# A change to a kernel

A Trainium2 kernel in Tile. Each change is traced through the code before it is run; then its result is given, and at the end why.

## The inputs

From the reference program:

~~~python
D_MODEL = 1024
BATCH = 1
SEQ = 256
DEPTH = 1
F32 = jnp.float32
MEM_LEN = 256
DIFF_HEADS = 8
DIFF_HEAD_DIM = 64
DIFF_V_DIM = 2 * DIFF_HEAD_DIM
ROPE_THETA = 500000.0
ROT_DIM = DIFF_HEAD_DIM // 4
Q_BLOCK = 128
GDN_HEADS = 8
GDN_HEAD_DIM = 128
CONV_WIDTH = 4
CHUNK = 64
MEM_HEADS = 4
MEM_HEAD_DIM = D_MODEL // MEM_HEADS
N_EXPERTS = 32
TOP_K = 4
EXPERT_FF = D_MODEL
SWIGLU_LIMIT = 7.0
SWIGLU_ALPHA = 1.702
EXPERT_BLOCK = 128
DEEPNORM_ALPHA = (2 * DEPTH) ** 0.25
DEEPNORM_BETA = (8 * DEPTH) ** -0.25
DIFF_QK_W = DIFF_HEADS * 2 * DIFF_HEAD_DIM
DIFF_V_W = DIFF_HEADS * DIFF_V_DIM
GDN_W = GDN_HEADS * GDN_HEAD_DIM
IN_SPLITS = (DIFF_QK_W, DIFF_QK_W, DIFF_V_W, GDN_W, GDN_W, GDN_W, GDN_W,
             GDN_HEADS, GDN_HEADS, D_MODEL, D_MODEL)
IN_PROJ_W = 3 * DIFF_QK_W + 4 * GDN_W + 2 * GDN_HEADS + 2 * D_MODEL
kernel_name = "hybrid_diffattn_gdn_moe_deepnorm"
~~~

The reference program's inputs, by name, type and shape:

~~~text
x: float32 [1, 256, 1024]
mem: float32 [1, 256, 1024]
positions: int32 [1, 256]
w_in: float32 [1, 1024, 9232]
diff_lambda_q1: float32 [1, 64]
diff_lambda_k1: float32 [1, 64]
diff_lambda_q2: float32 [1, 64]
diff_lambda_k2: float32 [1, 64]
diff_subln_g: float32 [1, 128]
w_diff_o: float32 [1, 1024, 1024]
gdn_conv_w: float32 [1, 4, 3072]
gdn_A_log: float32 [1, 8]
gdn_dt_bias: float32 [1, 8]
gdn_norm_g: float32 [1, 128]
w_gdn_o: float32 [1, 1024, 1024]
w_mix_o: float32 [1, 1024, 1024]
ln1_g: float32 [1, 1024]
ln1_b: float32 [1, 1024]
w_cq: float32 [1, 1024, 1024]
w_ck: float32 [1, 1024, 1024]
w_cv: float32 [1, 1024, 1024]
w_co: float32 [1, 1024, 1024]
ln2_g: float32 [1, 1024]
ln2_b: float32 [1, 1024]
w_router: float32 [1, 1024, 32]
b_router: float32 [1, 32]
w_exp_in: float32 [1, 32, 1024, 2048]
b_exp_in: float32 [1, 32, 2048]
w_exp_out: float32 [1, 32, 1024, 1024]
b_exp_out: float32 [1, 32, 1024]
ln3_g: float32 [1, 1024]
ln3_b: float32 [1, 1024]
~~~

## The kernel

This version passes the check below. Parts that the changes do not touch are left out, as marked.

~~~python
import math
from contextlib import ExitStack
import numpy as np
import concourse.bacc as bacc
import concourse.bass as bass
import concourse.tile as tile
from concourse import mybir
from concourse.bass_utils import run_bass_kernel_spmd
from concourse.masks import make_identity
from concourse._compat import with_exitstack
F32 = mybir.dt.float32
F32R = mybir.dt.float32r
BF16 = mybir.dt.bfloat16
I32 = mybir.dt.int32
U32 = mybir.dt.uint32
AF = mybir.ActivationFunctionType
OP = mybir.AluOpType
AX = mybir.AxisListType
P = 128
D = 1024
T = 256
NT = T // P
KT = D // P
E = 32
CAP = 64
HD = 8
NB = (2, 3, 3)
NRING = (3, 3, 3)
NG = 2
NS = 2
PX = 17
ALPHA = 2.0 ** 0.25
LAMBDA_INIT = 0.8 - 0.6 * math.exp(0.0)
NEG = -1.0e30
BIG = 3.0e38
ROPE_THETA = 500000.0
ROT = 16
DQ, DK, DV, GQ, GK, GV, GZ, GB, GA, GTA, GTB = (
    0, 1024, 2048, 3072, 4096, 5120, 6144, 7168, 7176, 7184, 8208)
@with_exitstack
def layer_kernel(ctx, tc, a, out, dbg=None):
    nc = tc.nc
    dbg = dbg or {}
    def probe(name, src):
        if name in dbg:
            nc.sync.dma_start(dbg[name], src)
    PSUM = bass.MemoryType.PSUM
    left, right = ExitStack(), ExitStack()
    def pool(stack, name, bufs=1, side="left"):
        return stack.enter_context(tc.tile_pool(name=name, bufs=bufs, side=side, reuse_waits="tile"))
    stP = ExitStack()
    pg = stP.enter_context(tc.tile_pool(name="pg", bufs=NB[0], space=PSUM, reuse_waits="tile"))
    pj = stP.enter_context(tc.tile_pool(name="pj", bufs=NB[1], space=PSUM, reuse_waits="tile"))
    pp = stP.enter_context(tc.tile_pool(name="pp", bufs=NB[2], space=PSUM, reuse_waits="tile"))
    keep = pool(ctx, "keep")
    ring = pool(ctx, "ring", bufs=NRING[0])
    def gbank(name):
        return pg.tile([P, 512], F32, tag="pg", name=name)
    def jbank(name):
        return pj.tile([P, 512], F32, tag="pj", name=name)
    def bank(name):
        return pp.tile([P, 512], F32, tag="pp", name=name)
    def v4(ps):
        return ps.rearrange("p (u c) -> p u c", u=4)
    def v2(ps, n=2):
        return ps.rearrange("p (u c) -> p u c", u=2)
# ... lines 67 to 75 left out
    def wchunk(view, name, parts=1):
        w = ring.tile([P, 8, 512], F32, tag="ring", name=name)
        n = 512 // parts
        for c in range(0, 512, n):
            nc.sync.dma_start(w[:, :, c:c + n], view[:, :, c:c + n])
        return w
    def sq(name, half):
        return a[name][0].rearrange("(k p) n -> p k n", p=P)[:, :, half * 512:half * 512 + 512]
    def split_load(dst, src, name):
        h, l = dst
        raw = ring.tile([P, KT, T], F32, tag="ring", name=name + "raw")
# ... lines 87 to 96 left out
    def hl_tile(p, tag, name):
        t = p.tile([P, 2, 8, T], F32R, tag=tag, name=name)
        return t[:, 0], t[:, 1]
    feat = wk.tile([P, 8 * 16 + 96 + 2], F32, name="feat")
    convw = feat[:, 128:224].rearrange("p (b w) -> p b w", w=4)
    gng, slg = feat[:, 224:225], feat[:, 225:226]
    rows = tp.tile([P, 16 + 256], F32, tag="u", name="rows")
    alog, dtb = rows[:, 0:8], rows[:, 8:16]
    lamv = rows[:, 16:272].rearrange("p (i d) -> p i d", i=4)
    posi = wk.tile([P, NT], I32, name="posi")
# ... lines 107 to 111 left out
    upper = wk.tile([P, P], F32, name="upper")
    nc.sync.dma_start(upper, a["masks"][:, 0:P])
    msk = mk.tile([P, 2 * P + 7 * 32], F32, name="msk")
    nc.sync.dma_start(msk, a["masks"][:, P:])
    ident = keep.tile([P, P], F32, name="ident")
    make_identity(nc, ident)
    iota_s = keep.tile([P, CAP], F32, name="iota_s")
    nc.gpsimd.iota(iota_s, pattern=[[1, CAP]], base=1, channel_multiplier=0,
                   allow_small_or_imprecise_dtypes=True)
    lgx = wk.tile([P, NT, E + 4], F32, name="lgx")
    m8 = wk.tile([P, NT, 8], F32, name="m8")
    Mk = wk.tile([P, NT, E], BF16, name="Mk")
    rest = wk.tile([P, NT, E + 4], F32, name="rest")
    nm = wk.tile([P, NT], F32, name="nm")
    s4 = keep.tile([P, NT], F32, name="s4")
    ones = wk.tile([P, P], F32, name="ones")
    nc.gpsimd.memset(ones, 1.0)
    def rsqrt(p, v, n, tag, steps=3):
        h = p.tile([P, n], I32, tag=tag + "h", name=tag + "h")
        nc.vector.tensor_scalar(h, v.bitcast(I32), 1, None, op0=OP.arith_shift_right)
        s = p.tile([P, n], I32, tag=tag + "s", name=tag + "s")
        nc.vector.tensor_scalar(s, h, -1.0, float(0x5F3759DF), op0=OP.mult, op1=OP.add)
        y = s.bitcast(F32)
        t = p.tile([P, n], F32, tag=tag + "t", name=tag + "t")
        r = p.tile([P, n], F32, tag=tag + "r", name=tag + "r")
        for _ in range(steps):
# ... lines 138 to 142 left out
    def rsqrt_cols(p, v, n, tag, steps=3, between=None):
        h = p.tile([P, n], I32, tag=tag + "h", name=tag + "h")
        nc.vector.tensor_scalar(h, v.bitcast(I32), 1, None, op0=OP.arith_shift_right)
        s = p.tile([P, n], I32, tag=tag + "s", name=tag + "s")
        nc.vector.tensor_scalar(s, h, -1.0, float(0x5F3759DF), op0=OP.mult, op1=OP.add)
        nh = p.tile([P, n], F32, tag=tag + "v", name=tag + "v")
        nc.vector.tensor_scalar(nh, v, -0.5, None, op0=OP.mult)
        y = s.bitcast(F32)
        t = p.tile([P, n], F32, tag=tag + "t", name=tag + "t")
        r = p.tile([P, n], F32, tag=tag + "r", name=tag + "r")
# ... lines 153 to 167 left out
    abT = tp.tile([P, T], F32, tag="th", name="abT")
# ... lines 169 to 172 left out
    ab = wk.tile([P, NT, 16], F32, name="ab")
# ... lines 174 to 176 left out
    def split(raw, shape, name):
        h = hl.tile(shape, F32R, tag="wh", name=name + "h")
        l = hl.tile(shape, F32R, tag="wl", name=name + "l")
        nc.scalar.activation(h, raw, AF.Copy)
        nc.vector.tensor_tensor(l, raw, h, op=OP.subtract)
        return h, l
    def proj_fm(ps, src, w, cb, name):
        nk = KT // 2
        for q in range(2):
            h, l = split(w[:, q * nk:(q + 1) * nk, cb * P:(cb + 1) * P], [P, nk, P], f"{name}{cb}_{q}")
            for kk in range(nk):
                k = q * nk + kk
                nc.tensor.matmul(ps, h[:, kk, :], src[0][:, k, :], start=k == 0, stop=False)
                nc.tensor.matmul(ps, h[:, kk, :], src[1][:, k, :], start=False, stop=False)
                nc.tensor.matmul(ps, l[:, kk, :], src[0][:, k, :], start=False, stop=k == KT - 1)
# ... lines 192 to 195 left out
        def products(t, k, h, l):
            ts, ps = slice(t * P, (t + 1) * P), pss[t][:, :n]
            nc.tensor.matmul(ps, src[0][:, k, ts], h, start=k == 0, stop=False)
            nc.tensor.matmul(ps, src[0][:, k, ts], l, start=False, stop=False)
            nc.tensor.matmul(ps, src[1][:, k, ts], h, start=False, stop=k == KT - 1)
# ... lines 201 to 214 left out
    def fm_chunk(src, view, name, half, done):
        w = wchunk(view, f"w_{name}{half}")
        def part(pr):
            ps = jbank(f"ps_{name}{half}{pr}")
            for j in range(2):
                proj_fm(ps[:, j * T:(j + 1) * T], src, w, pr * 2 + j, f"w{name}{half}")
            j0 = half * 4 + pr * 2
            done(slice(j0, j0 + 2), v2(ps))
        return [lambda: part(0), lambda: part(1)]
    def fm_pairs(src, view, name, done):
        for half in range(2):
            for part in fm_chunk(src, view(half), name, half, done):
                part()
    def gate_chunk(c):
        i, half = c // 2, c % 2
        return fm_chunk(xT, w_in[14 + c], f"gt{i}", half, lambda js, ps: nc.scalar.activation(
            gates[i][:, js, :], ps, AF.Tanh, scale=0.5))
    goT = hl_tile(A0, "goT", "goT")
    gates = [A0.tile([P, 8, T], F32, tag=f"gate{i}", name=f"gate{i}") for i in range(2)]
# ... lines 234 to 236 left out
    def split_evac(dst, hs, ts, ps, scale, name):
        h, l = dst[0][:, hs, ts], dst[1][:, hs, ts]
        nc.scalar.activation(h, ps, AF.Copy, scale=scale)
        nc.vector.scalar_tensor_tensor(l, ps, scale, h, op0=OP.mult, op1=OP.subtract)
    B32 = [slice(32 * b, 32 * b + 32) for b in range(4)]
    def cmask(i):
        return msk[:, None, 2 * P + 32 * i:2 * P + 32 * i + 32].to_broadcast([P, 4, 32])
    def c4(ps):
        return ps[:, 0:128].rearrange("p (u c) -> p u c", u=4)
    def turn(dst, src):
        nc.vector.transpose(dst.rearrange("p u c -> p (u c)"), src.rearrange("p u c -> p (u c)"))
    def diag(ps, l, r):
        for u in range(4):
            for b in range(4):
                nc.tensor.matmul(ps[B32[b], u * 32:u * 32 + 32], l[B32[b], u, :], r[B32[b], u, :],
                                 start=True, stop=True, tile_position=(32 * b, 32 * b))
    units = [(hl_, c) for hl_ in range(2) for c in range(2)]
    marks = []
    def gdn_proj(g, extra=()):
        res = []
        ws = [ws0.pop() if ws0 else wchunk(w_in[2 * g], f"w_g{g}0"), wchunk(w_in[2 * g + 1], f"w_g{g}1")]
        for i in range(3):
            dst = gp.tile([P, 2, T], F32, tag="qkv"[i] + "T", bufs=2, name=f"{'qkv'[i]}T{g}")
            u = tp.tile([P, 2, T], F32, tag="u", name=f"u{g}{i}")
# ... lines 261 to 272 left out
            th = tp.tile([P, 2, T], F32, tag="th", name=f"th{g}{i}")
# ... lines 274 to 278 left out
        zs = gp.tile([P, NT, 2 * P], F32, tag="zs", bufs=2, name=f"zs{g}")
# ... lines 280 to 285 left out
    def gdn_chain(g, QT, KTt, VT, zs):
        H = [2 * g, 2 * g + 1]
        Hs = slice(2 * g, 2 * g + 2)
        ps_n = gbank(f"ps_n{g}")
        for i, src in enumerate((QT, KTt)):
            s2 = tp.tile([P, 2, T], F32, tag="th", name=f"s2_{i}{g}")
# ... lines 292 to 296 left out
        sn = gp.tile([P, 4, P], F32, tag="vw", name=f"sn{g}").rearrange("p u c -> p (u c)")[:, 0:T]
# ... lines 298 to 301 left out
        ss = gp.tile([P, 2, NT, 2], F32, tag="ss", name=f"ss{g}")
# ... lines 303 to 309 left out
        bk = gp.tile([P, NT, 2], F32, tag="bk", name=f"bk{g}")
        nc.vector.tensor_tensor(bk, beta[:, :, Hs], rk, op=OP.mult)
        bk2 = gp.tile([P, NT, 2], F32, tag="bk2", name=f"bk2{g}")
        nc.vector.tensor_tensor(bk2, bk, rk, op=OP.mult)
        nbkg = gp.tile([P, 2], F32, tag="nbkg", name=f"nbkg{g}")
# ... lines 315 to 321 left out
        qkT = gp.tile([P, 4, P], F32, tag="qkT", name=f"qkT{g}")
# ... lines 323 to 328 left out
        L = gp.tile([P, 4, P], F32, tag="L", name=f"L{g}")
# ... lines 330 to 337 left out
        Lc, Rc, Tc = (gp.tile([P, 4, 32], F32, tag=n, name=f"{n}{g}") for n in ("Lc", "Rc", "Tc"))
# ... lines 339 to 348 left out
        R = gp.tile([P, 4, P], F32, tag="R", name=f"R{g}")
# ... lines 350 to 353 left out
        kx = gp.tile([P, 4, P], F32, tag="kx", name=f"kx{g}")
# ... lines 355 to 360 left out
        vb = gp.tile([P, 4, P], F32, tag="vb", name=f"vb{g}")
# ... lines 362 to 369 left out
        for n in range(4):
            p1 = gbank(f"p1_{g}_{n}")
            diag(p1, Lc, Rc)
            W = gp.tile([P, 4, 32], F32, tag="W", name=f"W{g}_{n}")
# ... lines 374 to 385 left out
        W = gp.tile([P, 4, 32], F32, tag="W", name=f"W{g}_4")
# ... lines 387 to 400 left out
        T6 = gp.tile([P, 4, 64], F32, tag="T6", name=f"T6{g}")[0:64]
# ... lines 402 to 404 left out
        W6 = gp.tile([P, 4, 64], F32, tag="W6", name=f"W6{g}")[0:64]
# ... lines 406 to 410 left out
        go = gp.tile([P, NT, 2, P], F32, tag="go", name=f"go{g}")
# ... lines 412 to 417 left out
        vw = gp.tile([P, 4, P], F32, tag="vw", name=f"vw{g}")
# ... lines 419 to 425 left out
        S = gp.tile([P, 2, P], F32, tag="T6", name=f"S{g}")
# ... lines 427 to 436 left out
        v1 = gp.tile([P, 2, P], F32, tag="W6", name=f"v1{g}")
# ... lines 438 to 446 left out
        gss = gp.tile([P, NT, 2], F32, tag="gss", name=f"gss{g}")
        for c in range(NT):
            for hh in range(2):
                j = tp.tile([P, P], F32, tag="same", bufs=1, name=f"gj{g}{c}{hh}")
                nc.scalar.activation(j, go[:, c, hh, :], AF.Square, accum_out=gss[:, c, hh:hh + 1])
        rq2 = gp.tile([P, NT, 2], F32, tag="rq2", name=f"rq2{g}")
# ... lines 453 to 456 left out
        gsc = gp.tile([P, NT, 2], F32, tag="gsc", name=f"gsc{g}")
# ... lines 458 to 467 left out
    def diff_v(g2):
        w = wchunk(w_in[12 + g2], f"w_dv{g2}")
        dv = dp.tile([P, NT, 512], F32, tag="dv", bufs=1, name=f"dv{g2}")
        pss = proj_tm(xT, w, 0, 512, f"dv{g2}")
        for t in range(NT):
            nc.scalar.activation(dv[:, t], pss[t], AF.Copy)
        return dv
    def diff_qk(g):
        w = wchunk(w_in[8 + g], f"w_d{g}")
        dT = dp.tile([P, 4, T], F32, tag="dT", bufs=1, name=f"dT{g}")
        pss = proj_tm(xT, w, 0, 512, f"d{g}")
        for t in range(NT):
            nm = f"d{g}{t}"
            tok = dp.tile([P, 512], F32, tag="tok", name="tok" + nm)
# ... lines 482 to 486 left out
            r4 = dp.tile([P, 4, 8, 8], F32, tag="r4", bufs=1, name="r4" + nm)
# ... lines 488 to 500 left out
    def diff_attn(g, dT, dv):
        do = dp.tile([P, NT, 2, P], F32, tag="do", bufs=1, name=f"do{g}")
        dss = dp.tile([P, NT, 2], F32, tag="dss", bufs=1, name=f"dss{g}")
        for hh in range(2):
            h = 2 * g + hh
            ex = dp.tile([P, 2, 2, T], F32, tag="ex", name=f"ex{h}")
            mx = dp.tile([P, 2, 2], F32, tag="mx", name=f"mx{h}")
            se = dp.tile([P, 2, 2], F32, tag="se", name=f"se{h}")
# ... lines 509 to 535 left out
            pT = dp.tile([P, 3, P], F32, tag="pT", name=f"pT{h}")
# ... lines 537 to 542 left out
            for t in range(NT):
                j = tp.tile([P, P], F32, tag="same", bufs=1, name=f"dj{h}{t}")
# ... lines 545 to 555 left out
    with tc.issue_after(marks[1].ins), tc.issue_after(marks[0].ins):
        beta = wk.tile([P, NT, HD], F32, name="beta")
        gdec = wk.tile([P, NT, HD], F32, name="gdec")
# ... lines 559 to 561 left out
        spx = wk.tile([P, NT, HD], F32, name="spx")
        spa = wk.tile([P, NT, HD], F32, name="spa")
        spu = wk.tile([P, NT, HD], F32, name="spu")
# ... lines 565 to 582 left out
        Gc = wk.tile([P, NT, HD], F32, name="Gc")
        Gn = wk.tile([P, NT, HD], F32, name="Gn")
        eG = wk.tile([P, NT, HD], F32, name="eG")
        eGl = wk.tile([P, NT, HD], F32, name="eGl")
# ... lines 587 to 592 left out
        upperb = wk.tile([P, P], BF16, name="upperb")
        onesb = wk.tile([P, P], BF16, name="onesb")
        nc.scalar.activation(upperb, upper, AF.Copy)
        nc.scalar.activation(onesb, ones, AF.Copy)
        identb = wk.tile([P, P], BF16, name="identb")
        nc.scalar.activation(identb, ident, AF.Copy)
        addm = wk.tile([P, 2, P], BF16, name="addm")
# ... lines 600 to 602 left out
        lprod = tp.tile([P, 2, 64], F32, tag="th", name="lprod")
        nc.vector.tensor_tensor(lprod[:, 0, :], lamv[:, 0, :], lamv[:, 1, :], op=OP.mult)
        nc.vector.tensor_tensor(lprod[:, 1, :], lamv[:, 2, :], lamv[:, 3, :], op=OP.mult)
        lsum = wk.tile([P, 2], F32, name="lsum")
        nc.vector.tensor_reduce(lsum, lprod, axis=AX.X, op=OP.add)
        nc.scalar.activation(lsum, lsum, AF.Exp)
        nlam = wk.tile([P, 1], F32, name="nlam")
# ... lines 610 to 612 left out
        posf = wk.tile([P, NT], F32, name="posf")
        nc.vector.tensor_copy(posf, posi)
        invf = np.power(np.float32(ROPE_THETA), -np.arange(0, ROT, 2, dtype=np.float32) / np.float32(ROT))
        ang = wk.tile([P, NT, 8], F32, name="ang")
        for i in range(8):
            nc.vector.tensor_scalar(ang[:, :, i], posf, float(invf[i]), None, op0=OP.mult)
        rr = wk.tile([P, NT, 8], F32, name="rr")
        rn = wk.tile([P, NT, 8], F32, name="rn")
        MAGIC = 12582912.0
        TWO_PI = 2.0 * math.pi
# ... lines 623 to 633 left out
        PI_LO = 3.1415925
        nc.vector.tensor_scalar(rr, rr, PI_LO, -PI_LO, op0=OP.min, op1=OP.max)
        nc.vector.tensor_scalar(rn, rn, PI_LO, -PI_LO, op0=OP.min, op1=OP.max)
        sin = wk.tile([P, NT, 8], F32, name="sin")
        cos = wk.tile([P, NT, 8], F32, name="cos")
# ... lines 639 to 659 left out
    def load_ln(name, p, tag):
        gb = p.tile([P, 2, D], F32, tag=tag, bufs=1, name=name + "_gb")
        nc.gpsimd.dma_start(gb[:, 0], a[name + "_g"].to_broadcast([P, D]))
        nc.gpsimd.dma_start(gb[:, 1], a[name + "_b"].to_broadcast([P, D]))
        return gb
    memT = hl_tile(mp_, "memT", "memT")
    xt = mp_.tile([P, NT, D], F32, tag="xt", name="xt")
    nc.gpsimd.dma_start(xt, a["x"][0].rearrange("(t p) d -> p t d", p=P))
    wr = mp_.tile([P, KT, E], F32, name="wr")
    br = mp_.tile([P, E], F32, name="br")
    wrs = mp_.tile([P, 2, E], F32, name="wrs")
    wrb = mp_.tile([P, KT, E], F32, name="wrb")
    lsum = mp_.tile([P, E], F32, name="lsum_r")
    lshift = mp_.tile([P, E], F32, name="lshift")
    mT = hl_tile(mq_, "mT", "mT")
    mkT = mq_.tile([P, 8, T], F32, name="mkT")
    ln1 = load_ln("ln1", mq_, "ln")
    def merge_a(js, ps):
        nc.vector.scalar_tensor_tensor(gates[0][:, js, :], gates[0][:, js, :], 1.0, ps, op0=OP.add, op1=OP.mult)
    def merge_b(js, ps):
        g0, g1 = gates[0][:, js, :], gates[1][:, js, :]
        nc.vector.scalar_tensor_tensor(g1, g1, 1.0, ps, op0=OP.add, op1=OP.mult)
        nc.vector.tensor_tensor(g0, g0, g1, op=OP.add)
        split_evac(mT, js, slice(0, T), g0, 0.5, "mT")
# ... lines 684 to 688 left out
    x2 = late.tile([P, NT, D], F32, name="x2")
    acc = late.tile([P, NT, D], F32, name="acc")
    Rt = late.tile([P, 2 * NT, E], F32, name="Rt")
    posm, Gt = Rt[:, 0:NT], Rt[:, NT:2 * NT]
    cnts = late.tile([P, E], F32, name="cnts")
    ln2T = late.tile([P, KT, 2], F32, name="ln2T")
    nc.gpsimd.dma_start(ln2T, a["ln2_T"])
    def moments(p, halves, tag, early=None):
        mv = p.tile([P, NT, 2], F32, tag="ln_mv", name=tag + "_mv")
        for t in range(NT):
            nc.vector.bn_aggr(mv[:, t], halves[:, t].rearrange("p a b -> p (a b)"))
        ve = p.tile([P, NT], F32, tag="ln_ve", name=tag + "_ve")
        nc.vector.tensor_scalar(ve, mv[:, :, 1], 1e-5, None, op0=OP.add)
        rs = rsqrt_cols(p, ve, NT, "ln", between=early and (lambda: early(mv)))
        nb = p.tile([P, NT], F32, tag="ln_nb", name=tag + "_nb")
        nc.vector.scalar_tensor_tensor(nb, mv[:, :, 0], -1.0, rs, op0=OP.mult, op1=OP.mult)
        return rs, nb
    def residual(src, wname, res, dst, done=None):
        st = wk.tile([P, NT, 2, 6], F32, tag="ln_st", name=wname + "st")
# ... lines 708 to 718 left out
    def turned(src, half, done):
        for t in range(NT):
            ps = bank(f"ps_turn{t}")
            for u in range(4):
                k = half * 4 + u
                nc.tensor.transpose(ps[:, u * P:(u + 1) * P], src[:, t, k * P:(k + 1) * P], ident)
            done(slice(half * 4, half * 4 + 4), slice(t * P, (t + 1) * P), v4(ps))
# ... lines 726 to 728 left out
    def ck_chunk(half):
        return fm_chunk(memT, sq("w_ck", half), "ck", half,
                        lambda js, ps: nc.scalar.activation(mkT[:, js, :], ps, AF.Copy))
# ... lines 732 to 742 left out
    mv_ = mq_.tile([P, NT, D], F32, tag="ln", name="mv_")
# ... lines 744 to 753 left out
    b1 = late.tile([3 * E, 2 * D], BF16, name="b1")
    sel3 = late.tile([3 * E, E], BF16, name="sel3")
    braw = ring2.tile([3 * E, 2 * D], F32, tag="ring2", name="braw")
# ... lines 757 to 780 left out
    cqT = mp_.tile([P, 8, T], F32, tag="xt", name="cqT")
    coT = hl_tile(mp_, "memT", "coT")
    def cross(h):
# ... lines 784 to 788 left out
        mx = tp.tile([P, 2], F32, tag="cmx", name=f"cmx{h}")
        se = tp.tile([P, 2], F32, tag="cse", name=f"cse{h}")
        ex = tp.tile([P, 2, T], F32, tag="u", name=f"cex{h}")
# ... lines 792 to 803 left out
        pT = tp.tile([P, 2, T], F32, tag="th", name=f"cpT{h}")
# ... lines 805 to 818 left out
    x2T = mp_.tile([P, 8, T], F32, tag="xt", name="x2T")
    ps_lg = [gbank(f"ps_lg{t}") for t in range(NT)]
    def router(half):
        turned(x2, half, lambda ks, ts, ps: nc.scalar.activation(x2T[:, ks, ts], ps, AF.Copy))
        for t in range(NT):
            for k in range(half * 4, half * 4 + 4):
                nc.tensor.matmul(ps_lg[t][:, 0:E], x2T[:, k, t * P:(t + 1) * P], wr[:, k, :], start=k == 0,
                                 stop=k == KT - 1)
    st = residual(coT, "w_co", x1, x2, router)
    def without_mean(mv):
        for t in range(NT):
            nc.vector.scalar_tensor_tensor(lgx[:, t, 0:E], lsum, mv[:, t, 0:1], ps_lg[t][:, 0:E],
                                           op0=OP.mult, op1=OP.add)
# ... lines 832 to 850 left out
    nc.tensor.matmul(ps[:, 0:E], upperb, Mk[:, 0], start=True, stop=True)
    nc.tensor.matmul(ps[:, E:2 * E], onesb, Mk[:, 0], start=True, stop=False)
    nc.tensor.matmul(ps[:, E:2 * E], upperb, Mk[:, 1], start=False, stop=True)
    nc.vector.tensor_tensor(posm, ps[:, 0:2 * E].rearrange("p (t e) -> p t e", t=NT), Mk, op=OP.mult)
    nc.tensor.matmul(ps_cnt[:, 0:E], onesb, Mk[:, 0], start=True, stop=False)
    nc.tensor.matmul(ps_cnt[:, 0:E], onesb, Mk[:, 1], start=False, stop=True)
    for t in range(NT):
        nc.scalar.activation(Gt[:, t], rest[:, t, 0:E], AF.Exp, bias=nm[:, t:t + 1], accum_out=s4[:, t:t + 1])
# ... lines 859 to 863 left out
    pg = ctx.enter_context(tc.tile_pool(name="pg2", bufs=2, space=PSUM, reuse_waits="tile"))
    pp = ctx.enter_context(tc.tile_pool(name="pp2", bufs=4, space=PSUM, reuse_waits="tile"))
    px = ctx.enter_context(tc.tile_pool(name="px2", bufs=2, space=PSUM, reuse_waits="tile"))
    stE = ExitStack()
    md = pool(stE, "md", bufs=2, side="right")
    ring3 = pool(ctx, "ring3")
    order = pool(ctx, "order")
    Rp = order.tile([P, 2 * NT, E], F32, name="Rp")
    tab_i = order.tile([1, 2 * E + 2], I32, name="tab_i")
    cnt_i, idx_i = tab_i[:, 0:E + 2], tab_i[:, E + 2:]
    RINGS = [(ring2, "ring2")] * 3 + [(ring, "ring"), (ring3, "r0"), (ring3, "r1"), (ring, "ring"), (ring, "ring"),
                                      (ring3, "r2"), (ring3, "r3")]
    nslot, last = [0], [None]
    def slot(shape, name):
        p, tag = RINGS[nslot[0] % len(RINGS)]
        nslot[0] += 1
        return p.tile(shape, F32, tag=tag, name=name)
    def fetch(dst, view):
        with tc.issue_after(last[0].ins) if last[0] and nslot[0] <= len(RINGS) else ExitStack():
            last[0] = nc.sync.dma_start(dst, view)
    def echunk(shape, view, name, parts=1):
        w = slot(shape, name)
        n = shape[1] // parts
        for k in range(0, shape[1], n):
            fetch(w[:, k:k + n], view[:, k:k + n])
        return w
    w1v = a["w_exp_in"][0].rearrange("e (c k p) n -> e c p k n", k=2, p=P)
    w2v = a["w_exp_out"][0].rearrange("e (c k p) n -> e c p k n", k=4, p=P)
    def of(v, e):
        return v[e] if isinstance(e, int) else v[bass.ds(e, 1)].rearrange("o c p k n -> (o c) p k n")
    def w1_views(e):
        return [([P, 2, 2 * D], of(w1v, e)[c]) for c in range(4)]
    def w2_views(e):
        return [([P, 4, D], of(w2v, e)[c]) for c in range(2)]
    BRANCH = (mybir.EngineType.PE, mybir.EngineType.DVE, mybir.EngineType.Activation)
    class Main:
        n, J, W = CAP, 2, 512
        def gate(self, name):
            return gbank(name)
        def bank(self, name):
            return bank(name)
        def tile(self, name):
            return md.tile([P, self.W], F32, tag="h", bufs=3, name=name)
    class Extra(Main):
        n, J, W = 32, 4, 256
        def gate(self, name):
            return px.tile([P, 512], F32, tag="px", name=name)
        bank = gate
        def tile(self, name):
            return md.tile([P, self.W], F32, tag="hx", bufs=3, name=name)
    main, extra = Main(), Extra()
    def gather(v, xg, oh, n, name, ks=(0, KT)):
        per = min(ks[1] - ks[0], 512 // n)
        for k0 in range(*ks, per):
# ... lines 918 to 922 left out
            for k in range(k0, k0 + per):
                sl = ps[:, (k - k0) * n:(k - k0 + 1) * n]
                if k % 2:
                    nc.vector.tensor_scalar(xg[:, k], sl, ln2T[:, k, 0:1], ln2T[:, k, 1:2], op0=OP.mult, op1=OP.add)
                else:
                    nc.scalar.activation(xg[:, k], sl, AF.Identity, scale=ln2T[:, k, 0:1], bias=ln2T[:, k, 1:2])
    def expert_in(v, sel, xg, chunks, nm, after=None):
        n, W = v.n, v.W
        ps2 = v.gate("pgt" + nm), v.gate("pup" + nm)
        sel = sel.to_broadcast([3 * E, n])
        for i, ps in enumerate(ps2):
            for j in range(v.J):
                nc.tensor.matmul(ps[j * n:(j + 1) * n, :W], sel, b1[:, i * D + j * W:i * D + (j + 1) * W],
                                 start=True, stop=False)
        for c, w in enumerate(chunks):
            for i, ps in enumerate(ps2):
                for kk in range(2):
                    for j in range(v.J):
                        nc.tensor.matmul(ps[j * n:(j + 1) * n, :W], xg[:, 2 * c + kk, :],
                                         w[:, kk, i * D + j * W:i * D + (j + 1) * W],
                                         start=False, stop=c == 3 and kk == 1)
            if after and c == 0:
                after()
        return ps2
    def expert_act(v, ps2, at, nm):
        expert_turn(v, expert_swiglu(v, ps2, nm), at, nm)
    def expert_swiglu(v, ps2, nm):
        W = v.W
        pgt, pup = ps2[0][:, :W], ps2[1][:, :W]
        hg, th, hu = v.tile("hg" + nm), v.tile("th" + nm), v.tile("hu" + nm)
        nc.vector.tensor_scalar(hg, pgt, 7.0, None, op0=OP.min)
        nc.scalar.activation(th, hg, AF.Tanh, scale=0.851)
        nc.vector.scalar_tensor_tensor(hg, th, 1.0, hg, op0=OP.add, op1=OP.mult)
        nc.vector.tensor_scalar(hu, pup, 7.0, -7.0, op0=OP.min, op1=OP.max)
        nc.vector.scalar_tensor_tensor(hu, hu, 1.0, hg, op0=OP.add, op1=OP.mult)
        return hu
    def expert_turn(v, hu, at, nm):
        W = v.W
        pt = v.bank("pt" + nm)
        for u in range(W // P):
            nc.tensor.transpose(pt[:, u * P:(u + 1) * P], hu[:, u * P:(u + 1) * P], ident)
        nc.scalar.activation(at, pt[:, :W], AF.Copy, scale=0.5)
    def expert_out(v, at, w2, swap, nm):
        n, J, W = v.n, v.J, v.W
        U = W // P
        at = at.rearrange("p (u c) -> p u c", c=P)
        py = v.bank("py" + nm)
# ... lines 970 to 978 left out
    def final(t, half, alloc):
        finals[t, half] = ps = alloc(f"pc{t}{half}_last")
        nc.tensor.matmul(ps, ident, acc[:, t, half * 512:half * 512 + 512], start=True, stop=False)
    def add_out(v, ct, y, rows, t, cols, nm):
        if finals:
            ps = finals[t, cols.start // 512]
            nc.tensor.matmul(ps[:, cols.start % 512:cols.start % 512 + cols.stop - cols.start],
                             ct[rows, t * P:(t + 1) * P], y[rows], start=False, stop=v is main)
            return
        pc = v.bank(f"pc{t}" + nm)[:, :cols.stop - cols.start]
        nc.tensor.matmul(pc, ct[rows, t * P:(t + 1) * P], y[rows], start=True, stop=True)
        nc.vector.tensor_tensor(acc[:, t, cols], acc[:, t, cols], pc, op=OP.add)
    def gate_rows(v, og, ct, nm):
        ps = v.bank("pct" + nm)
        for t in range(NT):
            nc.tensor.transpose(ps[:, t * P:(t + 1) * P], og[:, t], ident)
        nc.vector.tensor_copy(ct, ps[:, :T])
    def extra_in(pos, gate, sel, w1, base, at, ct, nm):
        n, J, W = extra.n, extra.J, extra.W
        U = W // P
        oh = md.tile([P, NT, n], F32, tag="ohx", bufs=1, name="oh" + nm)
        og = extra.tile("og" + nm)
        og4 = og.rearrange("p (t j n) -> p t j n", t=NT, j=J)
        xg = md.tile([P, KT, n], F32, tag="xgx", bufs=1, name="xg" + nm)
        nc.vector.scalar_tensor_tensor(oh, pos.to_broadcast([P, NT, n]), -float(base),
                                       iota_s[:, None, 0:n].to_broadcast([P, NT, n]), op0=OP.add, op1=OP.is_equal)
        for t in range(NT):
            nc.vector.tensor_tensor(og4[:, t], oh[:, t, None, :].to_broadcast([P, J, n]),
                                    gate[:, t, :, None].to_broadcast([P, J, n]), op=OP.mult)
        ps = extra.bank("xs" + nm)[:, :W]
        for t in range(NT):
            for j in range(J):
                nc.tensor.matmul(ps[j * n:(j + 1) * n], oh[:, t, :], x2[:, t, j * W:(j + 1) * W],
                                 start=t == 0, stop=t == NT - 1)
        xs = extra.tile("xs" + nm)
        nc.scalar.activation(xs, ps, AF.Copy)
        ps = extra.bank("xt" + nm)
        for u in range(U):
            nc.tensor.transpose(ps[:, u * P:(u + 1) * P], xs[:, u * P:(u + 1) * P], ident)
        gb = [ln2T[:, :, i].rearrange("p (j u) -> p j u", u=U)[:, :, :, None].to_broadcast([P, J, U, n])
              for i in range(2)]
        xv = xg.rearrange("p (j u) n -> p j u n", u=U)
        nc.vector.tensor_tensor(xv, ps[:, :W].rearrange("p (u j n) -> p j u n", u=U, j=J), gb[0], op=OP.mult)
        nc.vector.tensor_tensor(xv, xv, gb[1], op=OP.add)
        gate_rows(extra, og.rearrange("p (t s) -> p t s", t=NT), ct, nm)
        ps2 = expert_in(extra, sel, xg, w1, nm)
        expert_act(extra, ps2, at, nm)
    def extra_out(at, ct, w2, nm):
        extra_add(expert_out(extra, at, w2, False, nm), ct, nm)
    def extra_add(py, ct, nm):
        n, J, W = extra.n, extra.J, extra.W
        y = extra.tile("y" + nm)
        nc.scalar.activation(y, py, AF.Copy)
        for t in range(NT):
            for j in range(J):
                add_out(extra, ct, y, slice(j * n, (j + 1) * n), t, slice(j * W, (j + 1) * W), nm)
    def extra_tiles(nm):
        return (md.tile([P, 256], F32, tag="atx", bufs=1, name="at" + nm),
                md.tile([P, T], F32, tag="ctx", bufs=1, name="ct" + nm))
    def columns(e):
        es = slice(e, e + 1)
        return Rp[:, 0:NT, es], Rp[:, NT:2 * NT, es], sel3p[:, es]
    def overflow_in(e, cnt, w1, w2):
        state = extra_tiles(f"x{e}")
        with tc.If(cnt > CAP):
            with tc.If(cnt > CAP + 32):
                for base in range(CAP + 32, T, 32):
                    nm = f"x{e}_{base}"
                    extra_in(*columns(e), w1, base, *state, nm)
                    extra_out(*state, w2, nm)
            extra_in(*columns(e), w1, CAP, *state, f"x{e}")
        return state
    def overflow_others():
        pool = [mybir.EngineType.Pool]
        most = nc.values_load(cnt_i[0:1, E + 1:E + 2])
        with tc.If(most > CAP):
            with tc.For_i(0, E) as i:
                here = bass.ds(i, 1)
                cnt = nc.values_load(cnt_i[0:1, here])
                with tc.If(cnt > CAP):
                    idx = nc.values_load(idx_i[0:1, here], engines=pool, min_val=0, max_val=E - 1)
                    own = md.tile([P, 2 * NT, 1], F32, tag="own", bufs=1, name="own")
                    sel = md.tile([3 * E, 1], BF16, tag="ownsel", bufs=1, name="ownsel")
                    nc.vector.tensor_copy(own, Rp[:, 0:2 * NT, here])
                    nc.vector.tensor_copy(sel, sel3p[:, here])
                    def again(nm, shape, view):
                        w = ring3.tile(shape, F32, tag="r3", name="again" + nm)
                        nc.gpsimd.dma_start(w, view)
                        return w
                    def block(base):
                        nm = f"z{base}"
                        state = extra_tiles(nm)
                        extra_in(own[:, 0:NT], own[:, NT:], sel, (again(nm, s, w) for s, w in w1_views(idx)), base,
                                 *state, nm)
                        py = expert_out(extra, state[0], (again(nm, s, w) for s, w in w2_views(idx)), False, nm)
                        extra_add(py, state[1], nm)
                    block(CAP)
                    with tc.If(cnt > CAP + 32):
                        for base in range(CAP + 32, T, 32):
                            block(base)
    def overflow_out(e, cnt, state, w2):
        with tc.If(cnt > CAP):
            extra_out(*state, w2, f"x{e}")
    def prepare(pr):
        e = 2 * pr
        by = Rp if pr else Rt
        oh = md.tile([P, NT, 2, CAP], F32, tag="oh2", bufs=1, name=f"oh{pr}")
        og = md.tile([P, NT, 3, CAP], F32, tag="og2", bufs=1, name=f"og{pr}")
        for t in range(NT):
            nc.vector.tensor_tensor(oh[:, t], by[:, t, e:e + 2, None].to_broadcast([P, 2, CAP]),
                                    iota_s[:, None, :].to_broadcast([P, 2, CAP]), op=OP.is_equal)
        xg = md.tile([P, KT, 2 * CAP], F32, tag="xg", bufs=1, name=f"xg{pr}")
        if pr == 0:
            nc.vector.reciprocal(s4, s4)
            for t in range(NT):
                nc.scalar.activation(Gt[:, t], Gt[:, t], AF.Copy, scale=s4[:, t:t + 1])
        part = lambda *ks: gather(main, xg, oh.rearrange("p t n s -> p t (n s)"), 2 * CAP, f"xg{pr}", ks)
        rest = None
        if pr:
            part(0, KT)
        else:
            part(0, 2)
            rest = lambda: (part(2, 4), part(4, KT))
        for t in range(NT):
            nc.vector.tensor_tensor(og[:, t, 0:2], oh[:, t], by[:, NT + t, e:e + 2, None].to_broadcast([P, 2, CAP]),
                                    op=OP.mult)
            nc.vector.tensor_copy(og[:, t, 2], og[:, t, 0])
        return xg, og, rest
    nxt = prepare(0)
    room = main.tile("swap").rearrange("p (n e) -> p n e", e=E)
    mark, key, few, tmp = room[:, 0:2], room[:, 2], room[:, 3:5], room[:, 5:9]
    kmax, was = room[:, 9, 0:1], room[:, 9, 1:5]
    def swap(dst, src):
        np_, n = src.shape[0:2]
        mb = [mark[:np_, i:i + 1].to_broadcast([np_, n, E]) for i in range(2)]
        nc.vector.tensor_tensor(tmp[:np_, 0:n], src, mb[0], op=OP.mult)
        nc.vector.tensor_reduce(was[:np_, 0:n], tmp[:np_, 0:n], axis=AX.X, op=OP.add)
        nc.vector.tensor_tensor(tmp[:np_, 0:n], mb[0], src[:, :, PX:PX + 1].to_broadcast([np_, n, E]), op=OP.mult)
        nc.vector.tensor_tensor(dst, src, mb[1], op=OP.mult)
        nc.vector.tensor_tensor(dst, dst, tmp[:np_, 0:n], op=OP.add)
        nc.vector.tensor_copy(dst[:, :, PX:PX + 1], was[:np_, 0:n, None])
    sel3p = order.tile([3 * E, E], BF16, name="sel3p")
    nc.gpsimd.iota(few[:, 0], pattern=[[1, E]], base=0, channel_multiplier=0, allow_small_or_imprecise_dtypes=True)
    nc.gpsimd.iota(key, pattern=[[-1, E]], base=E - 1, channel_multiplier=0, allow_small_or_imprecise_dtypes=True)
    nc.gpsimd.memset(key[:, 0:NS], -BIG)
    nc.vector.scalar_tensor_tensor(key, cnts, float(E), key, op0=OP.mult, op1=OP.add)
    nc.vector.tensor_copy(few[:, 1], cnts)
    nc.vector.tensor_reduce(kmax, key, axis=AX.X, op=OP.max)
    nc.vector.tensor_scalar(mark[:, 0], key, kmax, None, op0=OP.is_equal)
    nc.vector.tensor_scalar(mark[:, 1], mark[:, 0], -1.0, 1.0, op0=OP.mult, op1=OP.add)
    swap(Rp, Rt)
    swap(sel3p[:, None, :], sel3[:, None, :])
    swap(few[0:1], few[0:1])
    nc.vector.tensor_copy(idx_i, few[0:1, 0])
    nc.vector.tensor_copy(cnt_i[0:1, E:E + 1], few[0:1, 1, PX:PX + 1])
    nc.vector.memset(few[0:1, 1, PX:PX + 1], 0.0)
    nc.vector.tensor_copy(cnt_i[0:1, 0:E], few[0:1, 1])
    nc.vector.tensor_reduce(kmax[0:1], few[0:1, 1], axis=AX.X, op=OP.max)
    nc.vector.tensor_copy(cnt_i[0:1, E + 1:E + 2], kmax[0:1])
    def acc_load():
        gb = slot([P, 3, D], "ln2_b2")
        fetch(gb[:, 0], a["ln2_g"].to_broadcast([P, D]))
        fetch(gb[:, 1], a["ln2_b"].to_broadcast([P, D]))
        ln2, b2 = gb[:, 0:2], gb[:E, 2]
        fetch(b2, a["b_exp_out"][0])
        return ln2, b2
    def acc_start(ln2, b2):
# ... lines 1146 to 1148 left out
        gT = main.tile("gT")[:E, :T]
# ... lines 1150 to 1158 left out
    for pr in range(E // 2):
        xg, og, rest = nxt
        Y = [md.tile([P, 512], F32, tag=f"Y{i}", bufs=1, name=f"Y{i}_{pr}") for i in range(2)]
        for i in range(2):
            e = 2 * pr + i
            w1 = []
            ex = e if e < NS else nc.values_load(idx_i[0:1, e:e + 1], engines=[mybir.EngineType.SP], min_val=0,
                                                 max_val=E - 1)
            for c, (sh, view) in enumerate(w1_views(ex)):
                w1.append(echunk(sh, view, f"w1_{e}_{c}"))
                if e == 1 and c == 0:
                    acc_start(*acc_load())
            w2 = [echunk(sh, view, f"w2_{e}_{c}", 4 if e == E - 1 and c else 1)
                  for c, (sh, view) in enumerate(w2_views(ex))]
            nm = f"{e}"
            cnt = nc.values_load(cnt_i[0:1, E:E + 1], engines=BRANCH) if e == PX else None
            if e == E - 1:
                for t, half in ((0, 0), (0, 1), (1, 0)):
                    final(t, half, bank)
            ps2 = expert_in(main, (sel3 if e < NS else sel3p)[:, e:e + 1], xg[:, :, i * CAP:(i + 1) * CAP], w1, nm, rest if e == 0 else None)
            hu = expert_swiglu(main, ps2, nm)
            if e == E - 1:
                final(1, 1, gbank)
            at = main.tile("at" + nm)
            state = overflow_in(e, cnt, w1, w2) if e == PX else None
            with tc.issue_after(nc.cur_bb.bb.instructions[-1]) if e == PX else ExitStack():
                expert_turn(main, hu, at, nm)
            if i == 0:
                cts = [md.tile([P, T], F32, tag=f"ct{j}", bufs=1, name=f"ct{j}_{pr}") for j in range(2)]
                for j in range(2):
                    gate_rows(main, og[:, :, j:j + 2].rearrange("p t a s -> p t (a s)"), cts[j], f"{pr}_{j}")
            py = expert_out(main, at, w2, i == 1, nm)
            for j in range(2):
                rows = slice(j * CAP, (j + 1) * CAP)
                nc.scalar.activation(Y[j ^ i][rows, :], py[rows, :], AF.Copy)
            if i == 1:
                if pr + 1 < E // 2:
                    nxt = prepare(pr + 1)
            if e == PX:
                overflow_out(e, cnt, state, w2)
        for t in range(NT):
            for half in range(2):
                add_out(main, cts[half], Y[half], slice(0, P), t, slice(half * 512, half * 512 + 512), f"{half}_{pr}")
        if pr == PX // 2:
            overflow_others()
    ln3 = slot([P, 2, D], "ln3")
    nc.sync.dma_start(ln3[:, 0], a["ln3_g"].to_broadcast([P, D]))
    nc.sync.dma_start(ln3[:, 1], a["ln3_b"].to_broadcast([P, D]))
    st = md.tile([P, NT, 2, 6], F32, tag="ln_st", bufs=1, name="ln3st")
    for t in range(NT):
        for half in range(2):
            nc.vector.bn_stats(st[:, t, half], finals[t, half])
    rs, nb = moments(md, st, "ln3")
    for t in range(NT):
        for half in range(2):
            hs = slice(half * 512, half * 512 + 512)
            y = acc[:, t, hs]
            nc.scalar.activation(y, finals[t, half], AF.Identity, scale=rs[:, t:t + 1], bias=nb[:, t:t + 1])
            nc.vector.tensor_tensor(y, y, ln3[:, 0, hs], op=OP.mult)
            nc.vector.tensor_tensor(y, y, ln3[:, 1, hs], op=OP.add)
            nc.sync.dma_start(out[0, t * P:(t + 1) * P, hs], y)
    stE.close()
def masks():
    p, f = np.arange(P)[:, None], np.arange(P)[None]
    q, c = p % 32, np.arange(32)[None]
    def level(s):
        return (q // (2 * s) == c // (2 * s)) & (q // s % 2 == 0) & (c // s % 2 == 1)
    low1 = (q // 2 == c // 2) & (q % 2 == 1) & (c % 2 == 0)
    parts = [f >= p, f < p, f > p, q == c, -1 * level(1), -1 * low1] + [level(s) for s in (2, 4, 8, 16)]
    return np.ascontiguousarray(np.concatenate([np.asarray(m, np.float32) for m in parts], 1))
_PLAIN = ["x", "positions", "w_diff_o", "w_gdn_o", "w_mix_o", "ln1_g", "ln1_b", "w_cq", "w_ck", "w_cv", "w_co",
          "ln2_g", "ln2_b", "w_router", "b_router", "w_exp_in", "b_exp_in", "w_exp_out", "b_exp_out", "ln3_g",
          "ln3_b"]
def layout(inputs):
    arr = {n: np.ascontiguousarray(inputs[n]) for n in _PLAIN}
# ... lines 1234 to 1256 left out
def build(arr, dbg_shapes=None):
    nc = bacc.Bacc("TRN2", target_bir_lowering=False, num_devices=1)
    a = {n: nc.dram_tensor(f"in_{n}_dram", v.shape, mybir.dt.from_np(v.dtype), kind="ExternalInput").ap()
         for n, v in arr.items()}
    out = nc.dram_tensor("out_0_dram", (1, T, D), F32, kind="ExternalOutput").ap()
    dbg = {n: nc.dram_tensor(f"dbg_{n}", s, F32, kind="ExternalOutput").ap()
           for n, s in (dbg_shapes or {}).items()}
    with tile.TileContext(nc) as tc:
        layer_kernel(tc, a, out, dbg)
    return nc
def kernel(**inputs):
    arr = layout(inputs)
    nc = build(arr)
    r = run_bass_kernel_spmd(nc, [{f"in_{n}_dram": v for n, v in arr.items()}], core_ids=[0])
    return r.results[0]["out_0_dram"]
~~~

## The check

Each version is built for the chip and then run in the instruction-level simulator with its race detector on. The run must end, and the outputs must be finite and agree with the reference within bounds. A version can fail by a data race, a semaphore race, a deadlock, NaN or inf, wrong values, a read of memory that it has not written, or a refusal by the build. The simulator fills memory that was never written with NaN and refuses most reads of bytes that still belong to an earlier tile. Tile gives a tile its slot at its first write; tiles of one tag take their slots in the order in which the code first writes them, while other ready work may be reordered; a deadlock over slots is found when the kernel is built. The race detector takes semaphore waits and drains, with what follows from them, as order. Queue order serves between TensorE's matmuls and transposes, except in the row-tile case below; on another engine it does not order a compute instruction's write after an earlier compute instruction's read, whatever the distance. It also counts as data races, when nothing orders them, two engines on one PSUM bank and 32-partition quadrant, reads included; two matmuls from different row tiles of one tiling mode into one bank and quadrant; and two Pool instructions in which different Q7 cores both read or both write the same 16 partitions, the cores being counted from each operand's start partition. A wait on an engine's compute instruction covers its earlier compute instructions. Most reads of SBUF or PSUM bytes last written under another tensor's name are refused, padding included.

## Change 1, to the kernel above

~~~diff
--- before.py
+++ after.py
@@ -869,8 +869,8 @@
     ring3 = pool(ctx, "ring3")
     order = pool(ctx, "order")
     Rp = order.tile([P, 2 * NT, E], F32, name="Rp")
-    tab_i = order.tile([1, 2 * E + 2], I32, name="tab_i")
-    cnt_i, idx_i = tab_i[:, 0:E + 2], tab_i[:, E + 2:]
+    tab_i = order.tile([1, 2 * E + 1], I32, name="tab_i")
+    cnt_i, idx_i = tab_i[:, 0:E + 1], tab_i[:, E + 1:]
     RINGS = [(ring2, "ring2")] * 3 + [(ring, "ring"), (ring3, "r0"), (ring3, "r1"), (ring, "ring"), (ring, "ring"),
                                       (ring3, "r2"), (ring3, "r3")]
     nslot, last = [0], [None]
@@ -895,7 +895,6 @@
         return [([P, 2, 2 * D], of(w1v, e)[c]) for c in range(4)]
     def w2_views(e):
         return [([P, 4, D], of(w2v, e)[c]) for c in range(2)]
-    BRANCH = (mybir.EngineType.PE, mybir.EngineType.DVE, mybir.EngineType.Activation)
     class Main:
         n, J, W = CAP, 2, 512
         def gate(self, name):
@@ -1038,20 +1037,16 @@
     def columns(e):
         es = slice(e, e + 1)
         return Rp[:, 0:NT, es], Rp[:, NT:2 * NT, es], sel3p[:, es]
-    def overflow_in(e, cnt, w1, w2):
+    def overflow_in(e, w1):
         state = extra_tiles(f"x{e}")
-        with tc.If(cnt > CAP):
-            with tc.If(cnt > CAP + 32):
-                for base in range(CAP + 32, T, 32):
-                    nm = f"x{e}_{base}"
-                    extra_in(*columns(e), w1, base, *state, nm)
-                    extra_out(*state, w2, nm)
-            extra_in(*columns(e), w1, CAP, *state, f"x{e}")
+        extra_in(*columns(e), w1, CAP, *state, f"x{e}")
         return state
     def overflow_others():
         pool = [mybir.EngineType.Pool]
-        most = nc.values_load(cnt_i[0:1, E + 1:E + 2])
-        with tc.If(most > CAP):
+        nc.vector.scalar_tensor_tensor(Rp[:, 0:NT, PX], Rp[:, 0:NT, PX], float(CAP + 32), Rp[:, 0:NT, PX],
+                                       op0=OP.is_gt, op1=OP.mult)
+        most = nc.values_load(cnt_i[0:1, E:E + 1])
+        with tc.If(most > CAP, preferred_fallthrough_block=False):
             with tc.For_i(0, E) as i:
                 here = bass.ds(i, 1)
                 cnt = nc.values_load(cnt_i[0:1, here])
@@ -1062,7 +1057,8 @@
                     nc.vector.tensor_copy(own, Rp[:, 0:2 * NT, here])
                     nc.vector.tensor_copy(sel, sel3p[:, here])
                     def again(nm, shape, view):
-                        w = ring3.tile(shape, F32, tag="r3", name="again" + nm)
+                        p, tag = RINGS[nslot[0] % len(RINGS)]
+                        w = p.tile(shape, F32, tag=tag, name="again" + nm)
                         nc.gpsimd.dma_start(w, view)
                         return w
                     def block(base):
@@ -1076,9 +1072,6 @@
                     with tc.If(cnt > CAP + 32):
                         for base in range(CAP + 32, T, 32):
                             block(base)
-    def overflow_out(e, cnt, state, w2):
-        with tc.If(cnt > CAP):
-            extra_out(*state, w2, f"x{e}")
     def prepare(pr):
         e = 2 * pr
         by = Rp if pr else Rt
@@ -1130,11 +1123,11 @@
     swap(sel3p[:, None, :], sel3[:, None, :])
     swap(few[0:1], few[0:1])
     nc.vector.tensor_copy(idx_i, few[0:1, 0])
-    nc.vector.tensor_copy(cnt_i[0:1, E:E + 1], few[0:1, 1, PX:PX + 1])
-    nc.vector.memset(few[0:1, 1, PX:PX + 1], 0.0)
+    own = few[0:1, 1, PX:PX + 1]
+    nc.vector.scalar_tensor_tensor(own, own, float(CAP + 32), own, op0=OP.is_gt, op1=OP.mult)
     nc.vector.tensor_copy(cnt_i[0:1, 0:E], few[0:1, 1])
     nc.vector.tensor_reduce(kmax[0:1], few[0:1, 1], axis=AX.X, op=OP.max)
-    nc.vector.tensor_copy(cnt_i[0:1, E + 1:E + 2], kmax[0:1])
+    nc.vector.tensor_copy(cnt_i[0:1, E:E + 1], kmax[0:1])
     def acc_load():
         gb = slot([P, 3, D], "ln2_b2")
         fetch(gb[:, 0], a["ln2_g"].to_broadcast([P, D]))
@@ -1171,8 +1164,11 @@
             w2 = [echunk(sh, view, f"w2_{e}_{c}", 4 if e == E - 1 and c else 1)
                   for c, (sh, view) in enumerate(w2_views(ex))]
             nm = f"{e}"
-            cnt = nc.values_load(cnt_i[0:1, E:E + 1], engines=BRANCH) if e == PX else None
             if e == E - 1:
+                ln3 = slot([P, 2, D], "ln3")
+                nc.sync.dma_start(ln3[:, 0], a["ln3_g"].to_broadcast([P, D]))
+                nc.sync.dma_start(ln3[:, 1], a["ln3_b"].to_broadcast([P, D]))
+                overflow_others()
                 for t, half in ((0, 0), (0, 1), (1, 0)):
                     final(t, half, bank)
             ps2 = expert_in(main, (sel3 if e < NS else sel3p)[:, e:e + 1], xg[:, :, i * CAP:(i + 1) * CAP], w1, nm, rest if e == 0 else None)
@@ -1180,9 +1176,8 @@
             if e == E - 1:
                 final(1, 1, gbank)
             at = main.tile("at" + nm)
-            state = overflow_in(e, cnt, w1, w2) if e == PX else None
-            with tc.issue_after(nc.cur_bb.bb.instructions[-1]) if e == PX else ExitStack():
-                expert_turn(main, hu, at, nm)
+            state = overflow_in(e, w1) if e == PX else None
+            expert_turn(main, hu, at, nm)
             if i == 0:
                 cts = [md.tile([P, T], F32, tag=f"ct{j}", bufs=1, name=f"ct{j}_{pr}") for j in range(2)]
                 for j in range(2):
@@ -1195,15 +1190,10 @@
                 if pr + 1 < E // 2:
                     nxt = prepare(pr + 1)
             if e == PX:
-                overflow_out(e, cnt, state, w2)
+                extra_out(*state, w2, f"x{e}")
         for t in range(NT):
             for half in range(2):
                 add_out(main, cts[half], Y[half], slice(0, P), t, slice(half * 512, half * 512 + 512), f"{half}_{pr}")
-        if pr == PX // 2:
-            overflow_others()
-    ln3 = slot([P, 2, D], "ln3")
-    nc.sync.dma_start(ln3[:, 0], a["ln3_g"].to_broadcast([P, D]))
-    nc.sync.dma_start(ln3[:, 1], a["ln3_b"].to_broadcast([P, D]))
     st = md.tile([P, NT, 2, 6], F32, tag="ln_st", bufs=1, name="ln3st")
     for t in range(NT):
         for half in range(2):
~~~

### Trace

**1. Hunks in order.**
(a) `tab_i` goes from 66 to 65 int32; `cnt_i` is columns 0..32, `idx_i` is 33..64.
(b) `BRANCH` goes.
(c) `overflow_in` loses both `If`s and its loop; `extra_in` at base 64 always runs.
(d) `overflow_others` first rewrites `Rp[:, 0:NT, PX]` in place, loads `cnt_i[E]`, and passes `preferred_fallthrough_block=False`.
(e) `again` uses `RINGS[nslot[0] % 10]` in place of tag "r3".
(f) `overflow_out` goes.
(g) The count of slot 17 becomes count·(count>96); the maximum goes to column E.
(h) At e=31, `ln3` is fetched and `overflow_others()` is called before the `final` calls.
(i) `expert_turn` loses its `issue_after`.
(j) `extra_out` runs unconditionally at e=17.
(k) The old calls after pr=8 and after the loop go.

**2. Table indices.** 65−33 = 32 columns remain for `idx_i`, matching `few[0:1, 0]` with E=32. Writers are `idx_i` (33..64), `cnt_i[0:1, 0:E]` (0..31) and `cnt_i[0:1, E:E + 1]` (32). Readers are column 32 by `most`, columns 0..31 by `here`, and `idx_i[e]` up to 31. Every column is written before it is read, and no printed line still uses E+1 of `cnt_i`. The printed uses of `BRANCH` went with `cnt` at e==PX.

**3. Count arithmetic.** `own` is `few[0:1, 1, PX:PX + 1]`, [1,1] fp32 in SBUF, used as in0, in1 and output on VectorE. It computes (count > 96)·count. With count 80 it gives 0; with 120 it gives 120. `few[0:1]` was written by `swap` beforehand. The copy to `cnt_i` and the reduction into `kmax` follow, so the old memset to zero is replaced by a conditional one. Input and output coincide element for element, so no shifted overlap arises. The name is also assigned inside `overflow_others`, where it is local. All operands start at partition 0, so the quadrant warning on two SBUF inputs does not apply.

**4. Are slot 17's tokens counted once?** Positions in `Rp` are 1-based within the expert, zero for tokens not chosen. Main handles 1..64. `extra_in` at base 64 matches pos−64 with 1..32, so 65..96. The rewrite keeps pos·(pos>96). When the dynamic loop reaches i=17 with count 120, `block(CAP)` looks for 65..96 and finds only zeros (−64 matches nothing), then `range(96, 256, 32)` handles 97..256. Nothing is doubled. For count ≤ 96 the table entry is 0 and the loop skips it. For count ≤ 64 the unconditional block has `oh` zero, so `og` and `ct` are zero; `xs` is 0, `xg` is the layer-norm bias, and the expert output is finite, contributing 0·finite. Values agree.

**5. Does anything need the old `Rp[..., PX]` after the rewrite?** Slot 17 belongs to pr=8; `prepare(8)` reads it at pr=7 and `extra_in` reads it at e=17. The rewrite stands at e=31. `prepare(15)` ran at the end of pr=14 and reads columns 30 and 31. All printed accesses are tracked on the tile `Rp`, so the write is held behind the earlier reads, though queue order alone on VectorE would not suffice. `own` in the loop reads it afterwards, a tracked dependency too. Closed by the single tile name.

**6. Which slot does `again` use?** Slots: one per chunk, six per expert, plus `ln2_b2` in e=1. e=0 takes 0..5; e=1 takes 6, then 7 for `ln2_b2`, then 8..12; e=17 starts at 103; e=31 starts at 187. Its w1 takes 187..190 (indices 7, 8, 9, 0), w2 takes 191 and 192 (1, 2), `ln3` takes 193 (3, tag "ring"). `nslot` is then 194, index 4, `(ring3, "r0")`. The previous r0 tile is slot 184, w1_30_3, whose readers are the matmuls of e=30, earlier in the code. No live e=31 tile sits in r0. With the old "r3", index 9 would be w1_31_2, live and read only later; the new line avoids this. Shapes are [P,2,2D] and [P,4,D], 4096 floats each, like the other r0 users. The generator yields one chunk at a time and its matmuls come before the next write, so one buffer is enough. Closed.

**7. `ln3` early.** Slot 193 shares "ring", whose users are 177, 183, 186, 187, 193. With three buffers 193 takes 183's place, w1_30_2, read in e=30. SP waits there only on work written before the `If`. Both halves of `ln3` are written, and it is read only at the end, with no later slot request. Hence no cycle.

**8. `overflow_others` before `final`.** Is `finals` empty then? The three `final` calls come in the next line, so `add_out` takes the `pc` path and adds into `acc`. Afterwards `final` copies `acc` to PSUM through `ident`, and overflow contributions are included. PSUM: pg2 2, pp2 4, px2 2 make 8 banks; the loop's printed banks are px. At e=31, three of pp's four go to finals, leaving one for `pt` and then `py`, as before. w1_31 and w2_31 DMAs may be outstanding at the loop; their semaphores are Tile's to manage, and they do not depend on the loop.

**9. Unconditional extra at e=17: slots.** Tag "hx" has 3: og, xs, hg, then th and hu in the places of og and xs, after `gate_rows` and the transposes have read them, later y. First writes follow code order. Tag "px" has 2: xs, xt, pct, pgt, pup, pt, py, then eight pc. Each has been read before the second next one needs it; pgt and pup are a pair and pt waits for their swiglu reads. "atx" and "ctx" are single, written before `extra_out` reads them. Main's "h" holds hg, th, hu; `at` is first written in `expert_turn`, when th and hg have been read. Removing `issue_after` only lets main's transposes move past extra work; tags "h"/"pp" and "hx"/"px" are disjoint, so no slot cycle results. `expert_out` is partly left out and is not guessed at.

**10. Row tiles in `extra_add`.** `ct[rows]` and `y[rows]` with 32 rows sit in row tile j. Each (t,j) has its own pc tile. j=0 and j=1 go to different banks; j=2 reuses the first bank only after VectorE added it into `acc`, a semaphore wait. The Trainium skill's PSUM page names different row tiles in one bank and quadrant as the collision, and this wait keeps them apart. In `expert_in` and xs the four column tiles write different quadrants, so each start flag clears only its own.

**11. Chunk lifetimes.** w1_17 tiles now stay until `extra_in`'s matmuls and w2_17 until `extra_out`; later fetches wait on them. Those matmuls need no later fetch, since `prepare(9)` between them takes no weight slot. Closed.

**12. Builder.** `preferred_fallthrough_block=False` is a keyword whose acceptance is not printed; it is the only unknown argument. `tab_i` shrinks by 4 bytes, so space is no concern.

**13. Weighing.** No fault was found. The riskiest new access is `again`'s write into a weight slot at e=31; `RINGS[nslot[0] % len(RINGS)]` resolves to r0, whose tile belongs to e=30, and that closes it. Small doubt remains on the keyword and on the loop beside outstanding DMAs. A pass is expected.

Verdict before the run: it passes the check (chance of passing: 82 in 100).

### Result

The version passed the check.

## Why change 1 passed

A near version deadlocked:

~~~text
DeadlockException: Deadlock detected!
Tile againz64_10786 (needed by I-10713, BassTileConditionalBlock from kernel.py::1049) is waiting for a slot of tag 'ring' of pool 'ring' (bufs=3); only 1 of that tag's slots is held (by ln3_10702), but this control-flow block can't start until as many are free as its body uses.
If the tiles on a line above must be live at the same time, raise bufs= for their tag or give some of them another tag.
  line 1259, in kernel: nc = build(arr)
  line 1254, in build: with tile.TileContext(nc) as tc:
~~~

From that version to this one:

~~~diff
--- before.py
+++ after.py
@@ -1058,5 +1058,5 @@
                     nc.vector.tensor_copy(sel, sel3p[:, here])
                     def again(nm, shape, view):
-                        p, tag = RINGS[(nslot[0] - 7) % len(RINGS)]
+                        p, tag = RINGS[nslot[0] % len(RINGS)]
                         w = p.tile(shape, F32, tag=tag, name="again" + nm)
                         nc.gpsimd.dma_start(w, view)
~~~

The riskiest place is the weight slot that `again` takes inside the conditional block at e=31. There `nslot[0]` is 194: e=31 starts at 187, six chunks reach 192, and `ln3` takes 193. `RINGS[nslot[0] % len(RINGS)]` gives index 4, `(ring3, "r0")`. That single slot was last used by slot 184, `w1_30_3`, whose matmuls come before the block and do not depend on it. No later tile takes r0.

The near version's `(nslot[0] - 7)` gives 187, index 7, `(ring, "ring")`. Slot 193 has index 3, so `ln3` is in that tag too. Its message supplies the deciding rule: a control-flow block cannot start until as many slots of the tag are free as its body uses. One of three was held, by `ln3_10702`, so the body evidently needs all three. `ln3` is read only in the closing scale and shift, after `finals`, which start from `acc`, which the block updates. So the block waits for `ln3`, and `ln3` is released only after the block.

Only `ln3` is named as held, so the readers of `w1_31_0` (slot 187) were likely scheduled ahead of the block.

On a chip. No chip run of this version is shown, and a pass in the simulator leaves that open.

The trace in hindsight. Step 6 decided it: its count of 194, index 4 and holder `w1_30_3` recounts correctly. Step 7 placed `ln3` in "ring" and its readers at the end. Not considered was that the block needs its slots free before it starts; r0 meets that rule because no tile read after the block sits there. Step 6's one-buffer argument for the w2 chunks, and step 9's px and hx order, rest partly on left-out lines of `expert_out`. The pass settles step 12's doubt about the keyword; step 13's doubt about fetches outstanding at the loop it settles, for the simulator, only if the inputs made `most > CAP` true, which is not shown. Step 6's remark on the old tag "r3" at e=31 was not run.

To carry over. When a conditional block is moved, compute which ring tag its tiles use at the new place, and check that the tiles of that tag held across the block by readers that depend on the block's results leave as many slots free as its body needs.
